# A change to a kernel

A Trainium2 kernel in Tile. Each change is traced through the code before it is run; then its result is given, and at the end why.

## The inputs

From the reference program:

~~~python
D_MODEL = 1024
BATCH = 1
SEQ = 512
DEPTH = 2
CHUNK = 64
N_MIXERS = 2
N_SB_LAYERS = (DEPTH + 1) // 2
N_RG_LAYERS = DEPTH // 2
SB_HEADS = 16
SB_HEAD_DIM = D_MODEL // SB_HEADS
Q_BLOCK = 128
RG_WIDTH = D_MODEL
RG_BLOCKS = 16
RG_BLOCK_DIM = RG_WIDTH // RG_BLOCKS
RG_CONV = 4
RG_C = 8.0
D_FF = 4 * D_MODEL
EPS = 1e-6
kernel_name = 'hybrid_stickbreak_rglru_encoder'
_drawn_inputs = setup_inputs
def setup_inputs(seed: int = 0) -> dict:
    key = jax.random.key(seed)
    ks = jax.random.split(key, 20)
    f32 = jnp.float32
    res_scale = (2.0 * DEPTH) ** -0.5
    x = jax.random.normal(ks[0], (BATCH, SEQ, D_MODEL), f32)
    norm_mix = 1.0 + 0.02 * jax.random.normal(ks[1], (DEPTH, D_MODEL), f32)
    norm_mlp = 1.0 + 0.02 * jax.random.normal(ks[2], (DEPTH, D_MODEL), f32)
    mlp_w1 = jax.random.normal(ks[3], (DEPTH, D_MODEL, D_FF), f32) * D_MODEL ** -0.5
    mlp_w2 = jax.random.normal(ks[4], (DEPTH, D_FF, D_MODEL), f32) * (D_FF ** -0.5 * res_scale)
    sb_w_qkv = jax.random.normal(ks[5], (N_SB_LAYERS, D_MODEL, 3 * D_MODEL), f32) * D_MODEL ** -0.5
    sb_w_o = jax.random.normal(ks[6], (N_SB_LAYERS, D_MODEL, D_MODEL), f32) * (D_MODEL ** -0.5 * res_scale)
    rg_w_in = jax.random.normal(ks[7], (N_RG_LAYERS, D_MODEL, 2 * RG_WIDTH), f32) * D_MODEL ** -0.5
    rg_conv_w = jax.random.normal(ks[8], (N_RG_LAYERS, RG_CONV, RG_WIDTH), f32) * RG_CONV ** -0.5
    rg_conv_b = 0.01 * jax.random.normal(ks[9], (N_RG_LAYERS, RG_WIDTH), f32)
    rg_w_a = jax.random.normal(ks[10], (N_RG_LAYERS, RG_BLOCKS, RG_BLOCK_DIM, RG_BLOCK_DIM), f32) * RG_BLOCK_DIM ** -0.5
    rg_b_a = 0.01 * jax.random.normal(ks[11], (N_RG_LAYERS, RG_WIDTH), f32)
    rg_w_x = jax.random.normal(ks[12], (N_RG_LAYERS, RG_BLOCKS, RG_BLOCK_DIM, RG_BLOCK_DIM), f32) * RG_BLOCK_DIM ** -0.5
    rg_b_x = 0.01 * jax.random.normal(ks[13], (N_RG_LAYERS, RG_WIDTH), f32)
    u = jax.random.uniform(ks[14], (N_RG_LAYERS, RG_WIDTH), f32, 0.9, 0.999)
    s = u ** (1.0 / RG_C)
    rg_lambda = jnp.log(s) - jnp.log1p(-s)
    rg_w_o = jax.random.normal(ks[15], (N_RG_LAYERS, RG_WIDTH, D_MODEL), f32) * (RG_WIDTH ** -0.5 * res_scale)
    norm_final = 1.0 + 0.02 * jax.random.normal(ks[16], (D_MODEL,), f32)
    return {'x': x, 'norm_mix': norm_mix, 'norm_mlp': norm_mlp, 'mlp_w1': mlp_w1, 'mlp_w2': mlp_w2,
            'sb_w_qkv': sb_w_qkv, 'sb_w_o': sb_w_o, 'rg_w_in': rg_w_in, 'rg_conv_w': rg_conv_w,
            'rg_conv_b': rg_conv_b, 'rg_w_a': rg_w_a, 'rg_b_a': rg_b_a, 'rg_w_x': rg_w_x,
            'rg_b_x': rg_b_x, 'rg_lambda': rg_lambda, 'rg_w_o': rg_w_o, 'norm_final': norm_final}
def setup_inputs(seed=0):
    import zlib
    import numpy as np
    out = dict(_drawn_inputs(seed))
    spreads = {}
    factors = {'norm_mix': 4.687,
     'norm_mlp': 3.514,
     'rg_conv_b': 13.136,
     'rg_b_a': 64.0,
     'rg_b_x': 51.19,
     'norm_final': 8.1}
    for name, (base, spread) in spreads.items():
        noise = np.random.default_rng([zlib.crc32(name.encode()), seed]).standard_normal(out[name].shape)
        drawn = base * np.exp(spread * noise) if base else spread * noise
        out[name] = __import__('jax').numpy.asarray(drawn.astype(out[name].dtype))
    for name, factor in factors.items():
        out[name] = (out[name] * factor).astype(out[name].dtype)
    return out
~~~

## The kernel

This version passes the check below. Parts that the changes do not touch are left out, as marked.

~~~python
from contextlib import ExitStack, nullcontext
from itertools import chain, count, islice
import numpy as np
import concourse.bass as bass
import concourse.tile as tile
from concourse import mybir
from concourse.masks import make_identity
from concourse._compat import with_exitstack
F32 = mybir.dt.float32
F32R = mybir.dt.float32r
AF = mybir.ActivationFunctionType
ALU = mybir.AluOpType
PSUM = bass.MemoryType.PSUM
P = 128
S = 512
D = 1024
C = D // P
DFF = 4096
H = 16
HD = 64
EPS = 1e-6
RG_C = 8.0
SCALE = HD ** -0.5
START = [
# ... lines 25 to 28 left out
FIRST = [(0, 0), (0, 1), (1, 0), (1, 1), *((i, k) for k in range(2, C) for i in range(2))]
WARM = 10
CUT = 2
PACE = 23.7
SCORE0, SCORES = 12, 19
VAL0, VALS = 35, 21
LESS = 4
SUMS = 4
BROAD = 8
EARLY = 5
# ... lines 39 to 54 left out
):
    nc = tc.nc
    V, A, G, PE = nc.vector, nc.scalar, nc.gpsimd, nc.tensor
    const = ctx.enter_context(tc.tile_pool(name="const", bufs=1))
    wpool = ctx.enter_context(tc.tile_pool(name="wpool", bufs=4))
    work = ctx.enter_context(tc.tile_pool(name="work", bufs=2))
    psum = ctx.enter_context(tc.tile_pool(name="psum", bufs=2, space=PSUM))
    TAGS = ("acc", "acc", "t", "t", "o", "o")
    turn = [0]
    def bank(tag=None):
        if tag is None:
            tag = TAGS[turn[0] % len(TAGS)]
            turn[0] += 1
        return psum.tile([P, S], F32, tag=tag, name=f"ps_{tag}")
    def f(ap):
        return ap.bitcast(F32)
    colt = const.tile([P, cols.shape[1]], F32, tag="colt", name="colt")
    def col(name):
        o, n = COLS[name]
        return colt[:, o : o + n]
    ones = const.tile([P, P], F32, tag="ones", name="ones")
    V.memset(ones, 1.0)
    ident = const.tile([P, P], F32, tag="ident", name="ident")
    make_identity(nc, ident)
    eps_t = const.tile([P, 1], F32, tag="eps", name="eps_t")
    V.memset(eps_t, EPS)
    A.activation(work.tile([P, 1], F32, tag="rt", name="early"), eps_t, AF.Sqrt)
    xgh = const.tile([P, C, S], F32R, tag="xgh", name="xgh")
    xgl = const.tile([P, C, S], F32R, tag="xgl", name="xgl")
    bh = const.tile([P, C, S], F32R, tag="bh", name="bh")
    bl = const.tile([P, C, S], F32R, tag="bl", name="bl")
    def halves(gname, c, xc):
        g = col(gname)[:, c : c + 1]
        A.activation(xgh[:, c, :], xc, AF.Identity, scale=g)
        return V.scalar_tensor_tensor(
            xgl[:, c, :], xc, g, f(xgh[:, c, :]), ALU.mult, ALU.subtract
        )
    def inv_rms(ps):
        r = work.tile([P, S], F32, tag="r", name="r")
        A.activation(r, ps, AF.Sqrt, bias=eps_t, scale=1.0 / D)
        V.reciprocal(r, r)
        return r
    class Squares:
        def __init__(self):
            self.acc = work.tile([P, S], F32, tag="ssq", name="ssq", bufs=1)
            self.begun = False
        def chunk(self, c, xc, last=None, pool=None):
            if not self.begun:
                self.begun = True
                A.activation(self.acc, xc, AF.Square)
            else:
                sq = (pool or work).tile([P, S], F32, tag="sq", name="sq")
                A.activation(sq, xc, AF.Square)
                if last is None:
                    G.tensor_tensor(self.acc, self.acc, sq, ALU.add)
                else:
                    with tc.issue_after(last.ins):
                        self.last = V.tensor_tensor(self.acc, self.acc, sq, ALU.add)
        def inv_rms(self):
            ps = bank("z")
            PE.matmul(ps, ones, self.acc, start=True, stop=True)
            return inv_rms(ps)
    def slab_parts(src, cuts):
        raw = wpool.tile([P, C, P], F32, tag="raw", name="raw", bufs=3)
        wh = wpool.tile([P, C, P], F32R, tag="wh", name="wh")
        wl = wpool.tile([P, C, P], F32R, tag="wl", name="wl")
        def fetch(i, queue=nc.sync):
            k = slice(*cuts[i : i + 2])
            queue.dma_start(out=raw[:, k, :], in_=src[:, k, :])
        def part(i):
            k = slice(*cuts[i : i + 2])
            A.copy(wh[:, k, :], raw[:, k, :])
            V.tensor_tensor(wl[:, k, :], raw[:, k, :], f(wh[:, k, :]), ALU.subtract)
        return wh, wl, fetch, part
    wpools, rawpools = [wpool], [wpool]
    slabs, loads = count(), count()
    adding, behind = [False], [None]
    def slab(src, cut=1, ks=range(C)):
        raws = rawpools[next(loads) % len(rawpools)]
        raw = raws.tile([P, C, P], F32, tag="raw", name="raw", bufs=3 if raws is wpool else 1)
        k = slice(ks.start, ks.stop)
        nc.sync.dma_start(out=raw[:, k, :], in_=src[:, k, :])
        pool = wpools[next(slabs) % len(wpools)]
        wh = pool.tile([P, C, P], F32R, tag="wh", name="wh")
        wl = pool.tile([P, C, P], F32R, tag="wl", name="wl")
        for i in range(cut):
            k = slice(ks.start + i * len(ks) // cut, ks.start + (i + 1) * len(ks) // cut)
            A.copy(wh[:, k, :], raw[:, k, :])
            if adding[0]:
                G.tensor_scalar(wl[:, k, :], f(wh[:, k, :]), -1.0, None, ALU.mult)
                G.dma_start(out=wl[:, k, :], in_=raw[:, k, :], accum_op=ALU.add)
            else:
                with tc.issue_after(behind[0]) if behind[0] else nullcontext():
                    V.tensor_tensor(wl[:, k, :], raw[:, k, :], f(wh[:, k, :]), ALU.subtract)
        return wh, wl
    def three(ps, ah, al, wh, wl, start, stop):
        PE.matmul(ps, wh, ah, start=start, stop=False)
        PE.matmul(ps, wl, ah, start=False, stop=False)
        PE.matmul(ps, wh, al, start=False, stop=stop)
    def dense(src, ah, al, tag=None, halves=None, ks=range(C), ps=None):
        wh, wl = halves or slab(src, ks=ks)
        ps = bank(tag) if ps is None else ps
        for k in ks:
            three(ps, ah[:, k, :], al[:, k, :], wh[:, k, :], wl[:, k, :], k == ks[0], k == ks[-1])
        return ps
    def beside(ws, ah, al, pss, at, ks=range(C)):
        for i, k in enumerate(ks):
            if i in at:
                at[i]()
            for ps, (wh, wl) in zip(pss, ws):
                three(ps, ah[:, k, :], al[:, k, :], wh[:, k, :], wl[:, k, :], i == 0, i == C - 1)
    ctx.enter_context(tc.manual_schedule(engines={mybir.EngineType.PE}))
    lams = {
        n: const.tile([P, C], F32, tag=f"lam_{n}", name=n)
        for n in ("ab", "pp", "den", "s1", "s2", "pl", "c8", "c4")
    }
    c8, c4 = lams["c8"], lams["c4"]
    def softplus():
        ab, pp, den, s1, s2, pl, _, _ = lams.values()
        lam = col("lam")
        V.tensor_scalar(ab, lam, -1.0, None, ALU.mult)
        V.tensor_tensor(ab, ab, lam, ALU.max)
        A.activation(pp, ab, AF.Sigmoid, scale=-1.0)
        yield
        V.tensor_scalar(den, pp, -1.0, 2.0, ALU.mult, ALU.add)
        V.reciprocal(den, den)
        V.tensor_tensor(s1, pp, den, ALU.mult)
        V.tensor_tensor(s2, s1, s1, ALU.mult)
        V.tensor_scalar(pl, s2, 1.0 / 17, 1.0 / 15, ALU.mult, ALU.add)
        for n in (13, 11, 9, 7, 5, 3, 1):
            V.tensor_tensor(pl, pl, s2, ALU.mult)
            V.tensor_scalar(pl, pl, 1.0 / n, None, ALU.add)
        V.tensor_tensor(pl, pl, s1, ALU.mult)
        V.tensor_scalar(den, lam, -1.0, 0.0, ALU.mult, ALU.max)
        V.scalar_tensor_tensor(c8, pl, 2.0, den, ALU.mult, ALU.add)
        V.tensor_scalar(c4, c8, RG_C * 0.5, None, ALU.mult)
        V.tensor_scalar(c8, c8, -RG_C, None, ALU.mult)
        yield
    soft = softplus()
    NB = S // P
    PAIRS = H // 2
    half = [slice(0, HD), slice(HD, P)]
    so, early = {}, {}
    home = ctx.enter_context(tc.tile_pool(name="home", bufs=1))
    HOMES = (*(("keep", 4),) * 4, *(("w3", 3),) * 3, ("osum", 1))
    def home_tile(tag, n, name):
        return home.tile([P, S], F32, tag=tag, name=name, bufs=n)
    with ExitStack() as actx:
        hp = actx.enter_context(tc.tile_pool(name="hp", bufs=2))
        sp = actx.enter_context(tc.tile_pool(name="sp", bufs=1))
        later = sp.tile([P, S], F32, tag="later", name="later")
# ... lines 206 to 211 left out
        for i in range(3):
            sc = sp.tile([P, S + 1], F32, tag=f"scan{i}", name=f"scan{i}")
            G.memset(sc[:, S : S + 1], 1.0)
            scans.append(sc)
        lasts = []
        for i in range(2):
            both = []
            for nm in ("h", "l"):
                t = sp.tile([P, 2 * P], F32R, tag=f"last{nm}{i}", name=f"last{nm}{i}")
                G.memset(f(t[:, :P]), 0.0)
                both.append(t)
            lasts.append(both)
        q, kh, kl, v, w = {}, {}, {}, {}, {}
        norm = {}
        def stacked(tag, parts):
            both = []
            for j in range(2):
                t = hp.tile([P, S], F32R, tag=f"{tag}{j}", name=f"{tag}{j}")
                for a, part in zip(half, parts):
                    nc.sync.dma_start(out=f(t[a, :]), in_=f(part[half[j], :]))
                both.append(t)
            return both
        def parted(x, tag):
            xh = hp.tile([P, S], F32R, tag=f"{tag}h", name=f"{tag}h", bufs=1)
            xl = hp.tile([P, S], F32R, tag=f"{tag}l", name=f"{tag}l", bufs=1)
            A.copy(xh, x)
            V.tensor_tensor(xl, x, f(xh), ALU.subtract)
            return xh, xl
        def q_halves(pair, ps):
            q[pair] = stacked("q", parted(ps, "x"))
        def first_halves(pq, pk):
            qh, ql = parted(pq, "x")
            h = hp.tile([P, S], F32R, tag="th", name="th", bufs=3)
            l = hp.tile([P, S], F32R, tag="tl", name="tl", bufs=3)
            A.copy(h, pk)
            V.tensor_tensor(l, pk, f(h), ALU.subtract)
            q[0], kh[0], kl[0] = [], [], []
            for j in range(2):
                for tag, two, to in (("q", (qh, ql), q), ("kh", (h, h), kh), ("kl", (l, l), kl)):
                    t = hp.tile([P, S], F32R, tag=f"{tag}{j}", name=f"{tag}{j}")
                    for a, part in zip(half, two):
                        nc.sync.dma_start(out=f(t[a, :]), in_=f(part[half[j], :]))
                    to[0].append(t)
        def k_halves(pair, ps):
            ks = hp.tile([P, S], F32, tag="ks", name="ks", bufs=1)
            V.tensor_tensor(ks, ps, norm["r"], ALU.mult)
            h, l = parted(ks, "x")
            kh[pair] = stacked("kh", (h, h))
            kl[pair] = stacked("kl", (l, l))
        def xg_step(ps, k, wh, wl):
            three(ps, xgh[:, k, :], xgl[:, k, :], wh[:, k, :], wl[:, k, :], k == 0, k == C - 1)
        def qk_steps(i, pair, then, halves=None, tag="acc"):
            if halves is None:
                behind[0] = lefts[-4].ins if len(lefts) > 3 else None
                with tc.issue_after(norm["copy"].ins):
                    halves = slab(w_qk[i, pair], CUT)
                behind[0] = None
            wh, wl = halves
            ps = bank(tag)
            for k in range(C):
                xg_step(ps, k, wh, wl)
                if k == C - 1:
                    then(pair, ps)
                yield
        warm = bank("z")
        for _ in range(WARM):
# ... lines 278 to 282 left out
        sums = work.tile([P, S], F32, tag="ssq", name="ssq", bufs=1)
        odd = hp.tile([P, S], F32, tag="ks", name="odd", bufs=1)
        sqs = [sums, odd, *(sc[:, :S] for sc in scans)]
        sqs += [work.tile([P, S], F32, tag=tag, name="sq") for tag in ("sq", "sq", "r")]
        others = {getattr(mybir.EngineType, e) for e in ("Activation", "DVE", "Pool", "SP")}
        with tc.manual_schedule(engines=others):
            for i in range(2):
                for j in range(2):
# ... lines 291 to 301 left out
            for kind, c in START:
                if kind == "x":
                    halves("mix0", c, xcs[c])
                elif kind != "s":
                    parts["qknm".index(kind)][3](c)
                else:
                    A.activation(sqs[c], xcs[c], AF.Square)
                    if c > 1:
                        e, acc = ((G, sums), (V, odd))[c % 2]
                        e.tensor_tensor(acc, acc, sqs[c], ALU.add)
            V.tensor_tensor(sums, sums, odd, ALU.add)
            for i, k in FIRST:
                xg_step(first[i], k, *parts[i][:2])
            first_halves(*first)
        def inverse():
# ... lines 317 to 322 left out
            rc, rp, rn = (work.tile([P, NB], F32, tag=n, name=n, bufs=1) for n in ("rc", "rp", "rn"))
            diag = work.tile([P, S], F32, tag="sq", name="diag")
            with tc.high_priority():
                norm["root"] = A.activation(rc, pc[:, :NB], AF.Sqrt, bias=eps_t, scale=1.0 / D)
                V.reciprocal(rc, rc)
# ... lines 328 to 336 left out
            r = work.tile([P, S], F32, tag="r", name="r")
# ... lines 338 to 341 left out
        def v_steps(m, tags=("acc",) * NB):
# ... lines 343 to 351 left out
            for t in range(NB):
                ts = slice(t * P, (t + 1) * P)
                ps = bank(tags[t])[:, : 2 * P]
                for k in range(C):
# ... lines 356 to 359 left out
                    if k == C - 1:
                        vt = hp.tile([P, 4, P], F32R, tag=f"v{t}", name=f"v{t}")
                        pv = ps.rearrange("p (h d) -> p h d", h=4)
                        rc = norm["rc"][:, t : t + 1]
                        A.activation(vt[:, :, :HD], pv, AF.Identity, scale=rc)
                        V.scalar_tensor_tensor(
                            vt[:, :, HD:], pv, rc, f(vt[:, :, :HD]), ALU.mult, ALU.subtract
                        )
                        v[m, t] = vt
                    if k % 2:
                        yield
        def so_part(c):
            wh, wl = slab(w_so[c], ks=range(EARLY))
            ps = bank("acc")
            for k in range(EARLY):
                three(ps, bh[:, k, :], bl[:, k, :], wh[:, k, :], wl[:, k, :], k == 0, k == EARLY - 1)
                if k == EARLY - 1:
                    early[c] = hp.tile([P, S], F32, tag="early", name="early")
                    A.copy(early[c], ps)
                yield
        def so_steps(c, tag):
            wh, wl = slab(w_so[c], CUT)
            ps = bank(tag)
            so[c] = ps, wh, wl
            for k in range(C - 2):
                three(ps, bh[:, k, :], bl[:, k, :], wh[:, k, :], wl[:, k, :], k == 0, False)
                yield
        def so_more(c, k):
            ps, wh, wl = so[c]
            three(ps, bh[:, k, :], bl[:, k, :], wh[:, k, :], wl[:, k, :], False, k == C - 1)
            yield
        def so_late(c, tag, k0):
            ps = bank(tag)
            so[c] = ps, *late[c]
            for k in range(k0, C - 1):
                wh, wl = late[c]
                three(ps, bh[:, k, :], bl[:, k, :], wh[:, k, :], wl[:, k, :], k == k0, False)
                yield
        class Spread:
            def __init__(self, tiles, k0):
                self.tiles = [t.rearrange("p (k f) -> p k f", f=P) for t in tiles]
                self.k0 = k0
            def __getitem__(self, at):
                k = at[1] - self.k0
                return self.tiles[k // 4][:, k % 4, :]
        def late_slab(c, k0, tags):
            raw = wpool.tile([P, C, P], F32, tag="raw", name="raw", bufs=3)
            nc.sync.dma_start(out=raw[:, k0:, :], in_=w_so[c][:, k0:, :])
            n = (C - k0 + 3) // 4
            tiles = [hp.tile([P, S], F32R, tag=t, name=t) for t in tags]
            for i in range(n):
                a, b = k0 + 4 * i, min(k0 + 4 * i + 4, C)
                h, l = (t[:, : (b - a) * P].rearrange("p (k f) -> p k f", f=P) for t in tiles[i::n])
                A.copy(h, raw[:, a:b, :])
                V.tensor_tensor(l, raw[:, a:b, :], f(h), ALU.subtract)
            late[c] = Spread(tiles[:n], k0), Spread(tiles[n:], k0)
        late = {}
        turns = [0]
        def score_steps(pair):
            for j in range(2):
                for qb in range(NB):
                    n = (qb + 1) * P
                    nn = max(n, 2 * P)
                    lhsT = q[pair][j][:, qb * P : n]
                    z = bank("z")
                    PE.matmul(z[:, :nn], lhsT, kh[pair][j][:, :nn], start=True, stop=False)
                    PE.matmul(z[:, :nn], lhsT, kl[pair][j][:, :nn], start=False, stop=True)
                    keep = home_tile("keep", 4, "keep")
                    pool = home if qb == NB - 1 else hp
                    wt = pool.tile([P, n], F32, tag=f"w{qb}", name=f"w{qb}", bufs=3)
                    if pair == 0:
                        V.tensor_tensor(keep[:, :n], z[:, :n], norm["r"][:, :n], ALU.mult)
                        z = keep
                    A.activation(wt, z[:, :n], AF.Sigmoid, scale=norm["rp"][:, qb : qb + 1])
                    A.activation(keep[:, :n], z[:, :n], AF.Sigmoid, scale=norm["rn"][:, qb : qb + 1])
                    t = wt[:, qb * P : n]
                    G.affine_select(
                        t, t, pattern=[[-1, P]], compare_op=ALU.is_gt,
                        fill=0.0, base=0, channel_multiplier=1,
                    )
                    sc = scans[turns[0] % 3]
                    turns[0] += 1
                    V.tensor_tensor_scan(
                        sc[:, S - n : S][:, ::-1], keep[:, :n][:, ::-1], later[:, S - n :][:, ::-1],
                        1.0, ALU.mult, ALU.max,
                    )
                    G.tensor_tensor(wt, wt, sc[:, S - n + 1 : S + 1], ALU.mult)
                    w[pair, j, qb] = wt
                    yield
        lows, lefts = [], []
        def low():
            pair, o = lows.pop()
            V.tensor_tensor(bl[:, pair, :], o, f(bh[:, pair, :]), ALU.subtract)
        def value_steps(pair):
            po, ready, left = {}, {}, {}
            o = None
            def turn(j, kb):
                n = S - kb * P
                tr = bank("t")
                for qb in range(kb, NB):
                    PE.transpose(
                        tr[:, (qb - kb) * P : (qb - kb + 1) * P],
                        w[pair, j, qb][:, kb * P : (kb + 1) * P], ident,
                    )
                if kb < NB - 1:
                    th = hp.tile([P, S], F32R, tag="th", name="th", bufs=3)
                    tl = hp.tile([P, S], F32R, tag="tl", name="tl", bufs=3)
                    dh, dl, q0 = th[:, :n], tl[:, :n], kb * P
                    ready[j, kb] = dh, dl, q0
                else:
                    mh, ml = lasts[j]
                    dh, dl, q0 = mh[:, P:], ml[:, P:], (kb - 1) * P
                    ready[j, kb] = mh, ml, q0
                with tc.high_priority():
                    A.copy(dh, tr[:, :n])
                    left[j, kb] = V.tensor_tensor(dl, tr[:, :n], f(dh), ALU.subtract)
                lefts.append(left[j, kb])
            def times(j, kb):
                nonlocal o
                if o is None:
                    o = home_tile("osum", 1, "osum")
                if kb == 0:
                    po[j] = bank("o")
                mh, ml, q0 = ready[j, kb]
                vt = v[pair // 2, kb][:, pair % 2 * 2 + j, :]
                PE.matmul(po[j][:, q0:], vt, mh, start=kb == 0, stop=False)
                PE.matmul(po[j][:, q0:], vt, ml, start=False, stop=kb == NB - 1)
                if kb == NB - 1:
                    tmp = hp.tile([HD, S], F32, tag="otmp", name="otmp", bufs=1)
                    A.copy(tmp, po[j][HD:, :])
                    V.tensor_tensor(o[half[j], :], po[j][:HD, :], tmp, ALU.add)
            order = [(j, kb) for j in range(2) for kb in range(NB)]
            for i, g in enumerate(order):
                turn(*g)
                yield
                if i == 1:
                    yield
                if i == 2 and lows:
                    with tc.issue_after(left[order[1]].ins):
                        low()
                if i > 1:
                    times(*order[i - 2])
                    yield
            for g in order[-2:]:
                times(*g)
                yield
            A.copy(bh[:, pair, :], o)
            lows.append((pair, o))
            if pair == PAIRS - 1:
                low()
            yield
        fill = []
        def qk(pair):
            if pair == 1:
                return [
                    (qk_steps(0, pair, q_halves, parts[2][:2], "t"), C),
                    (qk_steps(1, pair, k_halves, parts[3][:2], "o"), C),
                ]
            return [(qk_steps(1, pair, k_halves), C), (qk_steps(0, pair, q_halves), C)]
        for p in range(1, PAIRS):
            if p > 1 and p % 2 == 0:
                values = v_steps(p // 2)
            fill += qk(p)
            if p == 1:
                fill += [(v_steps(0, ("acc", "acc", "t", "o")), 2 * C)]
            else:
                fill += [(islice(values, C), C)]
        fill += [(so_part(c), EARLY) for c in (4, 5)]
# ... lines 528 to 530 left out
        LATE = sum(n for _, n in fill)
        fill += [(so_late(4, "t", EARLY), 2), (so_late(5, "t", EARLY), 2), (so_late(6, "o", 0), C - 1)]
        chains = []
        for p in range(PAIRS):
            less = LESS * (p == PAIRS - 1)
            chains += [
                [score_steps(p), 8, SCORE0 + PACE * p, SCORES - less],
# ... lines 538 to 542 left out
        due = sorted(
            (start + i * span / n, x, i)
            for x, (gen, n, start, span) in enumerate(chains) for i in range(n)
        )
        done = 0
        for i in range(n_fill):
# ... lines 549 to 553 left out
            if i == LATE:
# ... lines 555 to 557 left out
                for c in early:
                    G.tensor_tensor(x[c], x[c], early[c], ALU.add)
            next(steps)
            if i in (SUMS, BROAD):
                next(inv)
            if i == LATE // 2:
                next(soft)
            while done < len(due) and due[done][0] < i + 1:
                next(chains[due[done][1]][0])
                done += 1
        for _, x, _ in due[done:]:
            next(chains[x][0])
        for gen in (steps, *(c[0] for c in chains)):
            assert next(gen, None) is None
        for c in range(C - 1):
            for _ in so_more(c, C - 1):
                pass
            if c == 0:
                so_next = {C - 1: slab(w_so[C - 1], CUT)}
        x.append(home_tile(*HOMES[7], "x"))
        nc.sync.dma_start(out=x[7], in_=xT[:, 7, :])
    def add_x(c, ps):
        V.tensor_tensor(x[c], x[c], ps, ALU.add)
    def residual(srcs, gname, begun={}, ready={}, burst=False):
        sq = Squares()
        for c in range(C):
            add_x(c, begun[c][0] if c in begun else dense(srcs[c], bh, bl, halves=ready.get(c)))
            last = halves(gname, c, x[c])
            if not burst:
                sq.chunk(c, x[c])
        if burst:
            with tc.tile_pool(name="squares", bufs=C - 1) as pool:
                for c in range(C):
                    sq.chunk(c, x[c], last, pool)
        return sq
    sq = residual(w_so, "mlp0", so, so_next, burst=True)
    NQ = DFF // D
    HS = S // 2
    BLOCKS = 7
    class Mlp:
        PRODUCTS = {
            "P1": (0, "b11", None, "X", 0, False),
            "P5": (4, "b11", "b12", "V", 3, False),
            "P6": (5, "b11", "b22", "X", 1, True),
            "P3": (6, "b22", None, "V", 1, False),
            "P7": (1, "b12", "b22", "X", 3, True),
            "P2": (2, "b21", None, "W", 0, False),
            "P4": (3, "b11", "b21", "X", 2, False),
        }
        SOURCES = {"b11": (0, 0), "b12": (0, 1), "b21": (1, 0), "b22": (1, 1)}
        BANKS = "oottaazz"
        def __init__(self, ctx, layer, sq):
            self.layer, self.sq, self.r = layer, sq, None
            self.mp = ctx.enter_context(tc.tile_pool(name=f"mlp{layer}", bufs=2))
            self.c = [
                self.mp.tile([P, 2, S], F32, tag=f"c{i}", name=f"c{i}", bufs=1) for i in range(4)
            ]
            self.begun, self.a = set(), {}
            self.turns = count()
            self.blocks = ExitStack()
            self.bp = self.blocks.enter_context(tc.tile_pool(name=f"blocks{layer}", bufs=2))
            self.u, self.raws = {}, {}
        def y(self, t, h):
            return self.c[t // 2 * 2 + h][:, t % 2, :]
        def bank(self):
            tag = self.BANKS[next(self.turns) % 8]
            return bank("acc" if tag == "a" else tag)
        def squared(self, q4, c, ready=None):
            if self.r is None:
                def norm():
                    self.r = self.sq.inv_rms()
                self.first = [self.bank() for _ in range(2)]
                ws = [slab(w_m1[self.layer, i]) for i in range(2)]
                beside(ws, xgh, xgl, self.first, {4: norm} if self.layer else {})
                if self.r is None:
                    self.first.append(self.bank())
                    beside([slab(w_m1[self.layer, 2])], xgh, xgl, self.first[2:], {4: norm})
            if self.first:
                ps = self.first.pop(0)
            else:
                ps = dense(
                    w_m1[self.layer, q4 * C + c], xgh, xgl, halves=ready, ps=self.bank()
                )
            j, a = divmod(c, 2)
            if a == 0:
                self.u[j] = self.mp.tile([P, BLOCKS, HS], F32, tag="u", name="u", bufs=1)
# ... lines 644 to 647 left out
        def sums(self, j):
            u = self.u[j]
            for out, x, y, op in (
                (4, 1, 3, ALU.subtract), (5, 4, 0, ALU.subtract), (6, 5, 2, ALU.add),
                (1, 0, 1, ALU.subtract),
            ):
                V.tensor_tensor(u[:, out, :], u[:, x, :], u[:, y, :], op)
        def split(self, j):
# ... lines 656 to 663 left out
            else:
                h, l = (
                    self.bp.tile([P, BLOCKS, HS], F32R, tag=t, name=t) for t in ("sh", "sl")
                )
            u = self.u[j]
            A.copy(h, u)
            self.ready = V.tensor_tensor(l, u, f(h), ALU.subtract)
            self.a[j] = h, l
        def weights(self, q4, g, tag):
            return w_dn[self.layer, q4, g, *self.SOURCES[tag]]
        def load(self, q4):
            for g in range(2):
                for tag in ("b11", "b12", "b22"):
                    t = self.bp.tile([P, 2, S], F32, tag=tag, name=tag)
                    nc.sync.dma_start(out=t, in_=self.weights(q4, g, tag))
                    self.raws[tag, g] = t
        def operand(self, raw):
            pool = wpools[next(slabs) % len(wpools)]
            wh = pool.tile([P, C, P], F32R, tag="wh", name="wh")
            wl = pool.tile([P, C, P], F32R, tag="wl", name="wl")
            wh, wl = (t.rearrange("p (j k) f -> p j (k f)", j=2) for t in (wh, wl))
            A.copy(wh, raw)
            self.split_last = V.tensor_tensor(wl, raw, f(wh), ALU.subtract)
            return wh, wl
        def block(self, q4, name, g, far):
            _, b, to, *_ = self.PRODUCTS[name]
            if b == "b21":
                t = wpool.tile([P, C, P], F32, tag="raw", name="raw", bufs=3)
                t = t.rearrange("p (j k) f -> p j (k f)", j=2)
                nc.sync.dma_start(out=t, in_=self.weights(q4, g, b))
                self.raws[b, g] = t
            raw = self.raws[b, g]
            if name in far:
                G.dma_start(out=raw, in_=self.weights(q4, g, to), accum_op=ALU.add)
            elif to:
                ahead = None
                if far and (name, g) != ("P5", 0):
                    ahead = self.ready if name == "P5" else self.third
                with tc.issue_after(ahead.ins) if ahead else nullcontext():
                    V.tensor_tensor(raw, raw, self.raws[to, g], ALU.add)
            return self.operand(raw)
        def times(self, name, g, i, w, ps, new, cols=slice(0, S)):
            block = self.PRODUCTS[name][0]
            ts = slice(i * P, (i + 1) * P)
            wh, wl = w
            for jj in range(2):
                h, l = self.a[2 * g + jj]
                first, last = new and g == jj == 0, g == jj == 1
                for n, (x, y) in enumerate(((h, wh), (h, wl), (l, wh))):
                    PE.matmul(
                        ps, x[:, block, ts], y[:, jj, cols], start=first and n == 0,
                        stop=last and n == 2, skip_group_check=not new,
                    )
        def collect(self, name, i, ps, cols=slice(0, S)):
            out, less = self.PRODUCTS[name][4:]
            y = self.c[out][:, i, cols]
            if (out, i) in self.begun:
                V.tensor_tensor(y, y, ps, ALU.subtract if less else ALU.add)
            else:
                self.begun.add((out, i))
                A.activation(y, ps, AF.Copy, scale=-1.0 if less else 1.0)
        def down(self, q4, far=(), end=None):
            sums = {}
            def product(name, g):
                w = self.block(q4, name, g, far)
                to = self.PRODUCTS[name][3]
                new = name in ("P1", "P5", "P2")
                if to not in sums:
                    sums[to] = [self.bank() for _ in range(2)]
                for i in range(2):
                    self.times(name, g, i, w, sums[to][i], new)
                if g:
                    for i in range(2):
                        self.collect(name, i, sums[to][i])
            if end is None:
                for name in ("P1", "P5", "P6", "P3", "P7", "P2", "P4"):
                    for g in range(2):
                        product(name, g)
                return
            for g in range(2):
                for name in ("P1", "P5", "P2"):
                    product(name, g)
            self.third = self.split_last
            for name in ("P6", "P3", "P7"):
                for g in range(2):
                    product(name, g)
            end([self.block(q4, "P4", g, far) for g in range(2)], sums["X"])
        def quarters(self, between, far, end):
            loaded = {}
            for q4 in range(NQ):
                last = q4 == NQ - 1
                for c in range(2 * (q4 > 0), C):
                    with tc.high_priority() if last and c > C - 3 else nullcontext():
                        self.squared(q4, c, loaded.pop(c, None))
                        if c % 2:
                            self.sums(c // 2)
                            self.split(c // 2)
                    if last and c == C - 3:
                        loaded = {i: slab(w_m1[self.layer, q4 * C + i]) for i in (C - 2, C - 1)}
                    if c == 3 - 3 * (q4 == 0):
                        self.load(q4)
                    between(q4, c)
                if last:
                    self.down(q4, far, end)
                    break
                for c in range(2):
                    self.squared(q4 + 1, c)
                self.down(q4)
                self.sums(0)
                self.split(0)
            self.blocks.close()
    with ExitStack() as mctx:
        mlp = Mlp(mctx, 0, sq)
        squares = Squares()
        last = {}
        def feature(c, tag):
            pt = bank(tag)
            for t in range(NB):
                PE.transpose(
                    pt[:, t * P : (t + 1) * P], mlp.y(t, c // 4)[:, c % 4 * P : (c % 4 + 1) * P],
                    ident,
                )
            add_x(c, pt)
            last["low"] = halves("mix1", c, x[c])
        def end(ws, xs):
            for i in range(2):
                for g in range(2):
                    mlp.times("P4", g, i, ws[g], xs[i], False)
                mlp.collect("P4", i, xs[i])
                if i == 0:
                    for c in range(4, C):
                        feature(c, "zzoo"[c - 4])
                        squares.chunk(c, x[c])
        def between(q4, c):
            if (q4, c) == (0, C - 1):
                next(soft)
        mlp.quarters(between, ("P7", "P4"), end)
        begin = [bank("acc") for _ in range(2)]
        beside(
            [slab(w_in[C + i]) for i in range(2)], xgh, xgl, begin,
            {
                1: lambda: [feature(c, "z") for c in range(2)],
# ... lines 806 to 808 left out
        )
        behind[0] = last["low"].ins
        third = slab(w_in[C + 2])
        behind[0] = None
        sq = squares
        with tc.tile_pool(name="squares", bufs=4) as pool:
# ... lines 815 to 817 left out
    wmore = wctx.enter_context(tc.tile_pool(name="wmore", bufs=2))
    wpools[:] = [wpool, wpool, wmore]
    rawpools[:] = [wpool, wpool, wpool, wmore]
    with ExitStack() as rctx:
        rp1 = rctx.enter_context(tc.tile_pool(name="rp1", bufs=1))
        rp2 = rctx.enter_context(tc.tile_pool(name="rp2", bufs=2))
        graws = []
        for i in range(2):
            t = rp1.tile([P, 2, P], F32, tag=f"graw{i}", name=f"graw{i}")
            G.memset(t, 0.0)
            graws.append(t)
        def gate_weights(c):
            raw = graws[c % 2]
            for j in range(2):
                a = slice(j * HD, (j + 1) * HD)
                nc.sync.dma_start(out=raw[a, :, a], in_=w_gate[a, c])
            wh = rp2.tile([P, 2, P], F32R, tag="gh", name="gh", bufs=3)
            wl = rp2.tile([P, 2, P], F32R, tag="gl", name="gl", bufs=3)
            A.copy(wh, raw)
            V.tensor_tensor(wl, raw, f(wh), ALU.subtract)
            return wh, wl
        cw = col("conv")
        r = None
        mark = None
        def after(act):
            return tc.issue_after(act.ins) if act is not None else nullcontext()
        xc, aa, om, z, hs, gin, gw = ({} for _ in range(7))
        TURNS = ["acc", "acc", "t", "t", "o", *("acc", "acc", "t", "t") * 3]
        turns = [0, 0]
        first = [*begin]
        def norm():
            nonlocal r
            r = sq.inv_rms()
        def dense_in(i):
            adding[0] = turns[0] >= 6
            if r is None:
                first.append(bank("t"))
                beside([third], xgh, xgl, first[2:], {4: norm})
            turns[0] += 1
            if first:
                return first.pop(0)
            behind[0] = sq.last.ins if turns[0] < 6 else None
            return dense(w_in[i], xgh, xgl, tag=TURNS[turns[0] - 1])
        def conv(c):
# ... lines 862 to 865 left out
            aa[c], xc[c], om[c] = (
                rp1.tile([P, S], F32, tag=t, name=t, bufs=n)
# ... lines 868 to 901 left out
        def recur(chunks):
            nonlocal mark
            for c in chunks:
                a0 = rp2.tile([P, S], F32, tag="a0", name="a0")
                d = rp2.tile([P, S], F32, tag="d", name="d")
# ... lines 907 to 920 left out
        def gate(c):
            ps = dense_in(c)
            z[c] = rp1.tile([P, S], F32, tag="z", name="z", bufs=6)
            V.tensor_tensor(z[c], ps, r, ALU.mult)
        def gated(chunks):
            for c in chunks:
                with after(mark), after(high):
                    A.activation(z[c], z[c], AF.Gelu_apprx_tanh)
                with after(low):
                    V.tensor_tensor(z[c], hs[c], z[c], ALU.mult)
                A.copy(bh[:, c, :], z[c])
                V.tensor_tensor(bl[:, c, :], z[c], f(bh[:, c, :]), ALU.subtract)
# ... lines 933 to 942 left out
        adding[0] = False
# ... lines 944 to 954 left out
    with ExitStack() as mctx:
        lp = mctx.enter_context(tc.tile_pool(name="last", bufs=1))
        mlp = Mlp(mctx, 1, sq)
        def between(q4, c):
            t = c - 2
            if q4 < NQ - 1 or t not in range(NB):
                return
            for h in range(2):
                pt = mlp.bank()
                for i in range(4):
                    PE.transpose(
                        pt[:, i * P : (i + 1) * P], x[4 * h + i][:, t * P : (t + 1) * P], ident
                    )
                V.tensor_tensor(mlp.y(t, h), mlp.y(t, h), pt, ALU.add)
        gb = lp.tile([P, D], F32, tag="gb", name="gb")
        nc.sync.dma_start(out=gb, in_=g_final.broadcast_to([P, D]))
        ss = lp.tile([P, NB, 3], F32, tag="ss", name="ss")
        bias = lp.tile([P, NB], F32, tag="bias", name="bias")
        def square(t, h, i, cols=slice(0, S), end=False):
            junk = work.tile([P, S], F32, tag="sq", name="junk")
            A.activation(
                junk[:, cols], mlp.y(t, h)[:, cols], AF.Square, accum_out=ss[:, t, i : i + 1]
            )
            if not end:
                A.activation(
                    bias[:, t : t + 1], ss[:, t, i : i + 1], AF.Identity,
                    bias=bias[:, t : t + 1] if i else eps_t, scale=1.0 / D,
                )
        def scaled(t, h, cols=slice(0, S)):
            y = mlp.y(t, h)[:, cols]
            G.tensor_tensor(y, y, gb[:, h * S : (h + 1) * S][:, cols], ALU.mult)
        def finish(t, h, i, cut=None):
            ts = slice(t * P, (t + 1) * P)
            rt = work.tile([P, 1], F32, tag="rt", name="rt")
# ... lines 989 to 999 left out
        def end(ws, xs):
            for t in range(2):
                square(t, 0, 0)
                scaled(t, 0)
                square(t, 1, 1, end=True)
                finish(t, 1, 1)
            for t in range(2, 4):
                square(t, 1, 0)
                scaled(t, 1)
            for g in range(2):
                mlp.times("P4", g, 0, ws[g], xs[0], False)
            mlp.collect("P4", 0, xs[0])
            square(2, 0, 1, end=True)
            finish(2, 0, 1)
            mlp.collect("P4", 1, xs[1])
            for i in range(2):
                cols = slice(i * HS, (i + 1) * HS)
                ps = mlp.bank()[:, :HS]
                for g in range(2):
                    mlp.times("P4", g, 1, ws[g], ps, True, cols)
                mlp.collect("P4", 1, ps, cols)
                square(3, 0, 1 + i, cols, end=i == 1)
                if i == 0:
                    scaled(3, 0, cols)
            finish(3, 0, 2, HS)
        mlp.quarters(between, ("P4",), end)
COLS = {}
# ... lines 1027 to 1033 left out
def _slabs(w):
    k, n = w.shape
    w = w.reshape(k // D, C, P, n // P, P).transpose(0, 3, 2, 1, 4)
    return np.ascontiguousarray(w.reshape(-1, P, C, P))
def _col(v):
    return v.reshape(-1, P).T
def kernel(**inputs):
# ... lines 1041 to 1069 left out
    args = [
        nc.dram_tensor(f"in_{k}", a.shape, mybir.dt.from_np(a.dtype), kind="ExternalInput").ap()
        for k, a in arrays.items()
    ]
    args.append(nc.dram_tensor("out_0", (S, D), F32, kind="ExternalOutput").ap())
# ... lines 1075 to 1079 left out
~~~

## The check

Each version is built for the chip and then run in the instruction-level simulator with its race detector on. The run must end, and the outputs must be finite and agree with the reference within bounds. A version can fail by a data race, a semaphore race, a deadlock, NaN or inf, wrong values, a read of memory that it has not written, or a refusal by the build. The simulator fills memory that was never written with NaN and refuses most reads of bytes that still belong to an earlier tile. Tile gives a tile its slot at its first write; tiles of one tag take their slots in the order in which the code first writes them, while other ready work may be reordered; a deadlock over slots is found when the kernel is built. The race detector takes semaphore waits and drains, with what follows from them, as order. Queue order serves between TensorE's matmuls and transposes, except in the row-tile case below; on another engine it does not order a compute instruction's write after an earlier compute instruction's read, whatever the distance. It also counts as data races, when nothing orders them, two engines on one PSUM bank and 32-partition quadrant, reads included; two matmuls from different row tiles of one tiling mode into one bank and quadrant; and two Pool instructions in which different Q7 cores both read or both write the same 16 partitions, the cores being counted from each operand's start partition. A wait on an engine's compute instruction covers its earlier compute instructions. Most reads of SBUF or PSUM bytes last written under another tensor's name are refused, padding included.

## Change 1, to the kernel above

~~~diff
--- before.py
+++ after.py
@@ -128,7 +128,9 @@
         return wh, wl, fetch, part
     wpools, rawpools = [wpool], [wpool]
     slabs, loads = count(), count()
-    adding, behind = [False], [None]
+    adding, behind, heads = [False], [None], [None]
+    def behind_act():
+        return tc.issue_after(heads[0]) if heads[0] else nullcontext()
     def slab(src, cut=1, ks=range(C)):
         raws = rawpools[next(loads) % len(rawpools)]
         raw = raws.tile([P, C, P], F32, tag="raw", name="raw", bufs=3 if raws is wpool else 1)
@@ -139,7 +141,8 @@
         wl = pool.tile([P, C, P], F32R, tag="wl", name="wl")
         for i in range(cut):
             k = slice(ks.start + i * len(ks) // cut, ks.start + (i + 1) * len(ks) // cut)
-            A.copy(wh[:, k, :], raw[:, k, :])
+            with behind_act():
+                A.copy(wh[:, k, :], raw[:, k, :])
             if adding[0]:
                 G.tensor_scalar(wl[:, k, :], f(wh[:, k, :]), -1.0, None, ALU.mult)
                 G.dma_start(out=wl[:, k, :], in_=raw[:, k, :], accum_op=ALU.add)
@@ -172,11 +175,13 @@
     def softplus():
         ab, pp, den, s1, s2, pl, _, _ = lams.values()
         lam = col("lam")
+        sigmoid = yield
         V.tensor_scalar(ab, lam, -1.0, None, ALU.mult)
         V.tensor_tensor(ab, ab, lam, ALU.max)
-        A.activation(pp, ab, AF.Sigmoid, scale=-1.0)
-        yield
-        V.tensor_scalar(den, pp, -1.0, 2.0, ALU.mult, ALU.add)
+        with tc.issue_after(sigmoid.ins):
+            A.activation(pp, ab, AF.Sigmoid, scale=-1.0)
+        with tc.issue_after((yield).ins):
+            V.tensor_scalar(den, pp, -1.0, 2.0, ALU.mult, ALU.add)
         V.reciprocal(den, den)
         V.tensor_tensor(s1, pp, den, ALU.mult)
         V.tensor_tensor(s2, s1, s1, ALU.mult)
@@ -191,6 +196,7 @@
         V.tensor_scalar(c8, c8, -RG_C, None, ALU.mult)
         yield
     soft = softplus()
+    next(soft)
     NB = S // P
     PAIRS = H // 2
     half = [slice(0, HD), slice(HD, P)]
@@ -262,10 +268,8 @@
             three(ps, xgh[:, k, :], xgl[:, k, :], wh[:, k, :], wl[:, k, :], k == 0, k == C - 1)
         def qk_steps(i, pair, then, halves=None, tag="acc"):
             if halves is None:
-                behind[0] = lefts[-4].ins if len(lefts) > 3 else None
                 with tc.issue_after(norm["copy"].ins):
                     halves = slab(w_qk[i, pair], CUT)
-                behind[0] = None
             wh, wl = halves
             ps = bank(tag)
             for k in range(C):
@@ -413,7 +417,7 @@
                 A.copy(h, raw[:, a:b, :])
                 V.tensor_tensor(l, raw[:, a:b, :], f(h), ALU.subtract)
             late[c] = Spread(tiles[:n], k0), Spread(tiles[n:], k0)
-        late = {}
+        late, marks = {}, {}
         turns = [0]
         def score_steps(pair):
             for j in range(2):
@@ -431,7 +435,9 @@
                         V.tensor_tensor(keep[:, :n], z[:, :n], norm["r"][:, :n], ALU.mult)
                         z = keep
                     A.activation(wt, z[:, :n], AF.Sigmoid, scale=norm["rp"][:, qb : qb + 1])
-                    A.activation(keep[:, :n], z[:, :n], AF.Sigmoid, scale=norm["rn"][:, qb : qb + 1])
+                    marks["keep"] = A.activation(
+                        keep[:, :n], z[:, :n], AF.Sigmoid, scale=norm["rn"][:, qb : qb + 1]
+                    )
                     t = wt[:, qb * P : n]
                     G.affine_select(
                         t, t, pattern=[[-1, P]], compare_op=ALU.is_gt,
@@ -446,7 +452,7 @@
                     G.tensor_tensor(wt, wt, sc[:, S - n + 1 : S + 1], ALU.mult)
                     w[pair, j, qb] = wt
                     yield
-        lows, lefts = [], []
+        lows = []
         def low():
             pair, o = lows.pop()
             V.tensor_tensor(bl[:, pair, :], o, f(bh[:, pair, :]), ALU.subtract)
@@ -471,9 +477,10 @@
                     dh, dl, q0 = mh[:, P:], ml[:, P:], (kb - 1) * P
                     ready[j, kb] = mh, ml, q0
                 with tc.high_priority():
-                    A.copy(dh, tr[:, :n])
+                    head = A.copy(dh, tr[:, :n])
                     left[j, kb] = V.tensor_tensor(dl, tr[:, :n], f(dh), ALU.subtract)
-                lefts.append(left[j, kb])
+                if pair in (0, PAIRS - 2, PAIRS - 1):
+                    heads[0], behind[0] = head.ins, left[j, kb].ins
             def times(j, kb):
                 nonlocal o
                 if o is None:
@@ -503,6 +510,7 @@
             for g in order[-2:]:
                 times(*g)
                 yield
+            heads[0] = behind[0] = None
             A.copy(bh[:, pair, :], o)
             lows.append((pair, o))
             if pair == PAIRS - 1:
@@ -561,7 +569,7 @@
             if i in (SUMS, BROAD):
                 next(inv)
             if i == LATE // 2:
-                next(soft)
+                soft.send(marks["keep"])
             while done < len(due) and due[done][0] < i + 1:
                 next(chains[due[done][1]][0])
                 done += 1
@@ -683,7 +691,7 @@
             wl = pool.tile([P, C, P], F32R, tag="wl", name="wl")
             wh, wl = (t.rearrange("p (j k) f -> p j (k f)", j=2) for t in (wh, wl))
             A.copy(wh, raw)
-            self.split_last = V.tensor_tensor(wl, raw, f(wh), ALU.subtract)
+            self.cut = V.tensor_tensor(wl, raw, f(wh), ALU.subtract)
             return wh, wl
         def block(self, q4, name, g, far):
             _, b, to, *_ = self.PRODUCTS[name]
@@ -698,7 +706,7 @@
             elif to:
                 ahead = None
                 if far and (name, g) != ("P5", 0):
-                    ahead = self.ready if name == "P5" else self.third
+                    ahead = self.ready if name == "P5" else self.before
                 with tc.issue_after(ahead.ins) if ahead else nullcontext():
                     V.tensor_tensor(raw, raw, self.raws[to, g], ALU.add)
             return self.operand(raw)
@@ -740,11 +748,11 @@
                     for g in range(2):
                         product(name, g)
                 return
-            for g in range(2):
-                for name in ("P1", "P5", "P2"):
+            for g, names in enumerate((("P1", "P5", "P2"), ("P1", "P2", "P5"))):
+                for name in names:
                     product(name, g)
-            self.third = self.split_last
             for name in ("P6", "P3", "P7"):
+                self.before = self.cut
                 for g in range(2):
                     product(name, g)
             end([self.block(q4, "P4", g, far) for g in range(2)], sums["X"])
@@ -796,7 +804,7 @@
                         squares.chunk(c, x[c])
         def between(q4, c):
             if (q4, c) == (0, C - 1):
-                next(soft)
+                soft.send(mlp.ready)
         mlp.quarters(between, ("P7", "P4"), end)
         begin = [bank("acc") for _ in range(2)]
         beside(
~~~

### Trace

1. Hunks in order.
 - `adding, behind, heads`, `behind_act`: a new cell and a context helper.
 - `slab`: the `A.copy` into `wh` goes under that helper. Tags `wh`, `raw`.
 - `softplus`: a leading bare `sigmoid = yield`, with two blocks now under `issue_after`. Tiles `pp`, `den`.
 - `next(soft)` after creation.
 - `qk_steps`: the setting and clearing of `behind[0]` is gone.
 - `marks`: a new dict, filled in `score_steps`.
 - `lefts` is removed. `turn` fills `heads[0]` and `behind[0]` for pairs 0, 6 and 7, and `value_steps` clears them at its end.
 - The two later `next(soft)` calls become `send`.
 - `split_last` becomes `cut`, and `third` becomes `before`, which is reset for each of P6, P3 and P7.
 - `down`: for g = 1 the order is P1, P2, P5. Tags `wh`, `wl`, `raw`, and banks X, V and W.
 No shape or pool size changes, so no space sum is needed.

2. The generator. Before: two yields, advanced by two `next` calls. After: `next(soft)` stops at `sigmoid = yield`. `soft.send(marks["keep"])` resumes, issues two Vector ops and the ACT sigmoid, then stops while evaluating `(yield).ins`. That point is before the second context is entered and after the first has closed, so no context stays open across a suspension. `soft.send(mlp.ready)` resumes, writes `den` and runs through to c4 and c8, ending at the last `yield`. That makes three stops for three calls, with no StopIteration.

3. The primed call evaluates `col("lam")` early, perhaps before the DMA into `colt` is traced. Does that read unwritten bytes? It only forms the slice `colt[:, o : o + n]`; the first instruction reading it is the `V.tensor_scalar(ab, ...)` issued at the first `send`. A slot is given at first write, and slices before a write occur already in `G.memset(f(t[:, :P]), 0.0)`. The same Vector read stands at the same loop place, i == `LATE // 2`, as before.

4. Does `marks["keep"]` exist then? The printed fill counts are 8 + 8 + 16 = 32 for p = 1, six times 24 = 144 for p = 2..7, and 10 for the two `so_part`s. The total is at least 186, so `LATE // 2` is at least 93. Pair 0's first score step is due at SCORE0 = 12, so many marks are set by then. `mlp.ready` is assigned in `split`, whose printed tail always runs. At (0, 7), `self.split(c // 2)` has run for j = 3 before `between(q4, c)`. It is a Vector instruction, and the block holds a Vector op. `marks["keep"]` is an ACT instruction, and its block holds an ACT op.

5. The new edge in `slab`. `heads[0]` is the ACT copy `A.copy(dh, tr[:, :n])`, and the block holds an ACT copy. Could a cycle form: wh copy → head → transposes on PE → earlier matmul → the same wh? PE is in manual order, that is, trace order. The head's transposes were traced in `turn`, before the slab, and the matmuls using the new `wh` are traced after the slab. Every edge goes from a later-traced instruction to an earlier one.

6. Slots could turn that edge forward, so `th`/`tl` (3 buffers) need a walk. Turns 0, 1 and 2 of j = 0 take three slots. `times` 0 is traced at i = 2. Turn 3 uses `lasts`. Turn 4 takes the slot of turn 0, whose reader `times(0,0)` is already traced. Turn 5 takes turn 1's slot after `times` 1 (traced at i = 3). Turn 6 takes turn 2's after `times` 2 (i = 4). Turn 7 uses `lasts` again. At a pair boundary all eight `times` are traced. The head waits only on earlier-traced releases.
 For bank `t`, the tag's two slots are freed by the copy and the subtraction of earlier turns, or by fill work traced before.
 `wh` and `wl` have four slots in code order. The helper changes no first-write order within a tag.

7. `behind[0]` was lefts[-4] around the qk slabs only; now it is the newest `left` and reaches `so_part` and `so_steps` slabs too. It is a Vector instruction on a Vector subtraction, again traced earlier. For pairs 1 to 5 both cells stay None after pair 0's clear, which drops ordering only. The NoSync edges of `issue_after` carry no data dependency: the raw, wh and wl dependencies are still tracked, so dropping one exposes no read.
 Can stale cells leak into later phases? Each `value_steps` clears after its own turns, so the last one to end leaves None. The later `behind[0] = last["low"].ins` is unaffected. `adding[0]` is False while `heads` is set, so the DMA-accumulate branch is never mixed in.

8. In `qk_steps` the slab sits inside `issue_after(norm["copy"].ins)`, with nested blocks inside. Whether nesting adds or replaces, both targets are earlier-traced. The assignment of `norm["copy"]` is in lines left out, as are lines of `inverse` and `v_steps`; nothing is guessed there. No printed line still reads `lefts`, `self.third` or `self.split_last`.

9. The reorder in `down`. At g = 0, P1, P5 and P2 allocate X, V and W in the old order, with `first` = new and g == jj == 0 starting each bank. At g = 1: P1 accumulates into X and is collected to c[0]; P2 accumulates into W and is collected to c[0]; P5 accumulates into V and is collected to c[3]. The adds into c[0] keep the order P1, P2. Each of X, V and W holds its own two tiles, so no start clears another's bits; the Trainium skill's PSUM page limits that clearing to one bank and its quadrants.

10. Is operand content disturbed? P5 adds b12 into raw b11 in place. P1 reads b11 earlier in the same g, and P2 reads only b21. P6 then adds b11 into b22, and so needs the changed b11: P5 at both g values is still before P6. P7 adds b22 to b12 after P5 has used b12. P4 is in `far` in both layers, so it reads b21 from DRAM rather than from the recycled `raw` slot. All sums keep their values.

11. `before`: for P6 it is P5 g = 1's wl subtraction. For P3 it is unused, since `to` is None. For P7 in layer 1 it is P3 g = 1's subtraction; in layer 0 P7 is far. P5 at g = 1 uses `self.ready`. So `before` is set before every read, on the Vector engine, and points backwards. The two P4 operands held for `end` fit in the `wh` slots as before, since the swap leaves the number of tiles per pool rotation the same.

12. Weighing. The riskiest new access is the ACT copy into `wh` held behind `head`. It is closed by `turn` tracing its transposes and copy before the slab, with PE in manual order, and by `heads[0] = behind[0] = None`. The remaining doubt is hidden lines that use a removed name, or slot pressure under the stricter order. Forecast: the version should pass with the same arithmetic.

Verdict before the run: it passes the check (chance of passing: 90 in 100).

### Result

The version passed the check.

## Why change 1 passed

A near version read memory that it had not written, or went out of bounds:

~~~text
RuntimeError: Attempt to read data for sbuf tensor colt_67 (id: 6) accessed memory that's uninitialized
~~~

From that version to this one:

~~~diff
--- before.py
+++ after.py
@@ -176,7 +176,8 @@
         ab, pp, den, s1, s2, pl, _, _ = lams.values()
         lam = col("lam")
+        sigmoid = yield
         V.tensor_scalar(ab, lam, -1.0, None, ALU.mult)
         V.tensor_tensor(ab, ab, lam, ALU.max)
-        with tc.issue_after((yield).ins):
+        with tc.issue_after(sigmoid.ins):
             A.activation(pp, ab, AF.Sigmoid, scale=-1.0)
         with tc.issue_after((yield).ins):
~~~

The place most easily broken is the priming call. `send` with a value needs a started generator, so `next(soft)` now stands right after `soft = softplus()`. Everything in `softplus` before its first yield is issued there. The line `sigmoid = yield` stands ahead of the Vector operations, so at that point only the slice `lam = col("lam")` is formed. The first two operations in `softplus` that read `colt` are issued at `soft.send(marks["keep"])`, when i == `LATE // 2`; the third, `V.tensor_scalar(den, lam, -1.0, 0.0, ALU.mult, ALU.max)`, is issued at `soft.send(mlp.ready)`.

The near version lacked that line: its first yield sat in `with tc.issue_after((yield).ins)`, after both `V.tensor_scalar(ab, lam, ...)` and `V.tensor_tensor(ab, ab, lam, ALU.max)`. Priming issued those reads. The message names `colt_67` as read while uninitialized. The load of `colt` is not printed; likely it is traced later, and the reader is the `tensor_scalar` on `lam`, since the message does not name the instruction. The deciding rule comes from the code and the message: a read traced before the write of its bytes gets no dependency on that write. On the chip it would likely take stale bytes; not run.

The new `issue_after` targets were all traced before their blocks, and P5 for both g still precedes P6.

The trace in hindsight. The forecast was right. Steps 2 and 3 decided it: the primed call only forms a slice, and three stops serve three calls. Step 4's count of 32 + 144 + 10 = 186, so at least 93, holds. Step 10 is false in "P6 then adds b11 into b22": the table entry is `"P6": (5, "b11", "b22", ...)`, so `raw` is b11 and b22 is added into it, leaving b22 unchanged for P3 and P7. Its conclusion, P5 before P6, still stands. Steps 4, 8 and 12 touched left-out lines and said so for `inverse`, `v_steps` and hidden names. The result settles the doubts about removed names and about slot pressure under the stricter order.

To carry over. When a generator is primed so that later calls can use `send`, list every instruction before its first yield and check that the write of each operand is already traced at the priming call.
